# A change to a kernel

A Trainium2 kernel in raw Bass. Each change is traced through the code before it is run; then its result is given, and at the end why.

## The inputs

From the reference program:

~~~python
D_MODEL = 1024
BATCH = 1
SEQ = 256
DEPTH = 2
DEC_BATCH = 8
DEC_SEQ = 4
PAST_LEN = 2048
PAGE_SIZE = 128
MLA_HEADS = 8
Q_LORA = 384
KV_LORA = 256
NOPE_DIM = 64
ROPE_DIM = 32
V_DIM = 64
ROPE_BASE = 10000.0
Q_BLOCK = 128
SSM_HEADS = 8
SSM_HEAD_DIM = 64
SSM_INNER = SSM_HEADS * SSM_HEAD_DIM
SSM_GROUPS = 2
SSM_STATE = 128
SSM_CONV = 4
SSM_CONV_DIM = SSM_INNER + 2 * SSM_GROUPS * SSM_STATE
SSD_CHUNK = 128
MIX_AB_IN = Q_LORA + KV_LORA + ROPE_DIM + SSM_INNER + SSM_CONV_DIM + SSM_HEADS
MIX_AB_OUT = MLA_HEADS * V_DIM + SSM_INNER
CONF_CH = D_MODEL
CONF_K = 31
N_EXPERTS = 16
N_GROUPS = 4
TOP_K = 2
D_EXPERT = 256
DN_ALPHA = (2 * DEPTH) ** 0.25
DN_BETA = (8 * DEPTH) ** -0.25
EPS = 1e-6
kernel_name = 'hybrid_mla_ssd_conformer_moe_step'
~~~

The reference program's inputs, by name, type and shape:

~~~text
x_prompt: float32 [1, 256, 1024]
x_sample: float32 [8, 4, 1024]
cache_ckv: float32 [1, 160, 128, 256]
cache_kpe: float32 [1, 160, 128, 32]
state_ssm: float32 [1, 8, 8, 64, 128]
state_ssm_conv: float32 [1, 8, 3, 1024]
state_conf_conv: float32 [1, 8, 30, 1024]
page_table: int32 [8, 16]
w_in_ab: float32 [1, 1024, 2216]
g_q_norm: float32 [1, 384]
g_kv_norm: float32 [1, 256]
w_uq: float32 [1, 384, 8, 96]
w_uk: float32 [1, 256, 8, 64]
w_uv: float32 [1, 256, 8, 64]
ssm_conv_w: float32 [1, 4, 1024]
ssm_conv_b: float32 [1, 1024]
ssm_dt_bias: float32 [1, 8]
ssm_a_log: float32 [1, 8]
ssm_d: float32 [1, 8]
ssm_norm_g: float32 [1, 512]
w_out_ab: float32 [1, 1024, 1024]
conf_w_in: float32 [1, 1024, 2048]
conf_b_in: float32 [1, 2048]
conf_dw_w: float32 [1, 31, 1024]
conf_dw_b: float32 [1, 1024]
conf_norm_g: float32 [1, 1024]
conf_norm_b: float32 [1, 1024]
conf_w_out: float32 [1, 1024, 1024]
conf_b_out: float32 [1, 1024]
ln_mix_g: float32 [2, 1024]
ln_mix_b: float32 [2, 1024]
ln_ffn_g: float32 [2, 1024]
ln_ffn_b: float32 [2, 1024]
w_router: float32 [1024, 16]
router_bias: float32 [16]
moe_w_gate: float32 [2, 16, 1024, 256]
moe_w_up: float32 [2, 16, 1024, 256]
moe_w_down: float32 [2, 16, 256, 1024]
~~~

## The kernel

This version passes the check below. Parts that the changes do not touch are left out, as marked.

~~~python
from contextlib import ExitStack
import numpy as np
import concourse.bass as bass
from concourse import mybir
F32 = mybir.dt.float32
I32 = mybir.dt.int32
ALU = mybir.AluOpType
ACT = mybir.ActivationFunctionType
AX = mybir.AxisListType.X
P = 128
D = 1024
KC = D // P
SEQ = 256
NB, NS = 8, 4
T = SEQ + NB * NS
TILES = ((0, 128), (128, 128), (256, 32))
H = 8
QL, R, E_PE, VD = 384, 256, 32, 64
NSTATE = 128
NP = 16
NEG = -1.0e30
EPS = 1e-6
ALPHA = 4.0 ** 0.25
SCALE = 96.0 ** -0.5
NE = 16
CAP = 64
MAX_EXTRA = 8
SLOT_ROWS = (NE + MAX_EXTRA) * CAP
NOBODY = 1 << 20
KW = 31
HIST = KW - 1
def const_layout():
    widths = [("ident", P), ("ones", P), ("tri", P), ("tri_strict", P), ("mask_ssd", P), ("mask_q", P),
              ("tri_s", 32), ("blk_s", 32), ("mask_ssd_s", 32), ("bmask", NB), ("mask_new", 64),
              ("cos", 48), ("sin", 48), ("row_of", NE), ("prio16", NE), ("prio4", 4), ("valid", 3),
              ("eps", 1), ("item_thr", 64), ("item_k", MAX_EXTRA)]
    at, cols = 0, {}
    for name, w in widths:
        cols[name] = (at, at + w)
        at += w
    return cols, at
CONST, NCONST = const_layout()
def constants():
    c = np.zeros((P, NCONST), np.float32)
    i = np.arange(P)
    def put(name, value):
        a, b = CONST[name]
        value = np.asarray(value, np.float32)
        c[:value.shape[0], a:b] = value.reshape(value.shape[0], b - a)
# ... lines 50 to 81 left out
    put("item_thr", np.broadcast_to(np.tile(np.arange(1, 5) * CAP, NE), (P, 64)))
    put("item_k", np.broadcast_to(np.arange(MAX_EXTRA), (P, MAX_EXTRA)))
    return c
def param_layout():
    widths = [("g_q", 3), ("conv_w", 32), ("conv_b", 8), ("g_y", 4), ("d_skip", 4), ("dt_bias", 8),
              ("a_log", 8), ("b_in", 16), ("dw_w", 8 * KW), ("dw_b", 8), ("gn", 8), ("bn", 8),
              ("r_bias", NE), ("w_router", KC * NE), ("g_kv", R)]
    at, cols = 0, {}
    for name, w in widths:
        cols[name] = (at, at + w)
        at += w
    return cols, at
PARAM, NPARAM = param_layout()
class Chain:
    def __init__(self, engine, sem):
        self.engine, self.sem, self.count = engine, sem, 0
    def step(self, instruction):
        self.count += 1
        instruction.then_inc(self.sem, 1)
        self.engine.wait_ge(self.sem, self.count)
def hybrid_trunk(nc, a, o):
    ctx = ExitStack()
    with ctx:
        def sb(name, cols, dt=F32):
            return ctx.enter_context(nc.sbuf_tensor(name, [P, cols], dt))
        def sem(name):
            return ctx.enter_context(nc.semaphore(name))
        ps = [ctx.enter_context(nc.psum_tensor(f"bank{i}", [P, 512], F32)) for i in range(8)]
        X = sb("x_tok", 3 * D)[:].rearrange("p (t d) -> p t d", t=3)
        xT_t = sb("x_ch", KC * T)
        XT = xT_t[:].rearrange("p (c t) -> p c t", c=KC)
        ROWS = sb("rows", 2 * D)[:].rearrange("p (r d) -> p r d", r=2)
        C = sb("consts", NCONST)
        PM = sb("params", NPARAM)
        slot_t = sb("slots", 3 * 6144)
        M = sb("mixer", 24472)
        small = sb("small", 640)
        ints = sb("ints", 64, I32)
        def cst(name, rows=P):
            lo, hi = CONST[name]
            return C[0:rows, lo:hi]
        def prm(name):
            lo, hi = PARAM[name]
            return PM[:, lo:hi]
        def at(t, off, *dims):
            n = int(np.prod(dims))
            v = t[:, off:off + n]
            if len(dims) == 1:
                return v
            names = "abcd"[:len(dims)]
            return v.rearrange(f"p ({' '.join(names)}) -> p {' '.join(names)}", **dict(zip(names[1:], dims[1:])))
        ident, ones = cst("ident"), cst("ones")
        WUQN = at(slot_t, 0, 3, 4, P)
        WUQP = at(slot_t, 1536, 3, 256)
        WUK = at(slot_t, 2304, 4, R)
        WUV = at(slot_t, 3328, 2, H * VD)
        CK = at(slot_t, 4352, 3, R)
        CKT = at(slot_t, 5120, 2, T)
        KPT = at(slot_t, 5696, T)
        S1 = 6144
        DX = at(slot_t, S1, 3, 512)
        DXE = at(slot_t, S1 + 1536, 3, 512)
        BTOK = at(slot_t, S1 + 3072, 3, 256)
        BM = at(slot_t, S1 + 3840, NB, 256)
        L = at(slot_t, S1 + 5888, H, T)
        E = at(slot_t, S1 + 8192, 4, T)
        H1 = at(slot_t, S1 + 9344, 512)
        H2 = at(slot_t, S1 + 9856, 512)
        Y = at(slot_t, S1 + 10368, 4, T)
        RG = at(slot_t, S1 + 11520, 2, T)
        WIN = at(M, 0, 4, KC, P)
        WTOK = at(M, 4096, KC, 296)
        H0 = at(M, 0, NB, 512)
        T1 = at(M, 4096, 4, T)
        SQ = at(M, 5248, 4, T)
        TK = at(M, 6464, 3, 296)
        HQ = at(M, 7352, 3, T)
        CAT = at(M, 8216, KC, T)
        QN = at(M, 10520, 4, T)
        QA = at(M, 11672, 2, H, T)
        XP = at(M, 16280, KC, 3 + SEQ)
        XS = at(M, 18352, KC, NB, 7)
        XB = at(M, 18800, KC, T)
        ZT = at(M, 21104, 4, T)
        CS = at(M, 22256, KC, NB * NS)
        QPT = at(M, 22512, 3, 256)
        TMP = at(M, 23280, 4, 128)
        WOUT = at(M, 16280, KC, D)
        QP = at(xT_t, 0, H, T)
        S = at(M, 0, 2080)
        PT = at(M, 2080, NP, P)
        PNT = at(M, 4128, P)
        OS = at(M, 4256, R)
        PP = at(M, 4512, 2, 384)
        PPT = at(M, 5280, 2, 384)
        SS, RK, TDT = small[:, 0:3], small[:, 3:6], at(small, 8, 3, 8)
        DT, DTA, T3 = at(small, 32, 3, 8), at(small, 56, 3, 8), at(small, 80, 3, 8)
        NA = small[:, 104:112]
        ACS, TOE, DEC = small[:, 112:224], small[:, 224:248], small[:, 248:328]
        DTAM = at(small, 328, NB, 8)
        KPE = at(small, 392, 3, 32)
        KT = at(small, 488, 3, 32)
        BST, MV, RST = at(small, 584, 2, 6), small[:, 596:598], small[:, 598:600]
        MXP, RSP = at(small, 600, 2, 4), at(small, 608, 2, 4)
        MXS, RSS = small[:, 616:620], small[:, 620:624]
# ... lines 187 to 189 left out
        ring_ld = [sem(f"ring_ld{i}") for i in range(4)]
# ... lines 191 to 211 left out
            "po_kept"))
        s_mm, s_kept, s_new, s_max, s_exp, sT_mm, sT_kept, so_mm, so_kept, soT_mm, soT_kept = map(sem, (
            "s_mm", "s_kept", "s_new", "s_max", "s_exp", "sT_mm", "sT_kept", "so_mm", "so_kept", "soT_mm", "soT_kept"))
        kv_ld = ring_ld + [sem(f"kv_ld{n}") for n in range(4)]
        v_used, omla_mm, cat_kept, h2_stored, h0_stored, ckv_stored, conv_stored, ld_pages = map(sem, (
            "v_used", "omla_mm", "cat_kept", "h2_stored", "h0_stored", "ckv_stored", "conv_stored", "ld_pages"))
        QAS = at(M, 6464, 2, NB, 32)
        QPS = at(M, 6976, NB, 32)
        pages = sb("pages", NB * NP, I32)
        NCH, ROW = 8, R + E_PE
        PAGES = [at(slot_t, 6144 + n * 8 * ROW, 4, 2, ROW) for n in range(5)] + [
            at(M, 16280 + n * 8 * ROW, 4, 2, ROW) for n in range(3)]
        V_ORDER = ((0, 1, 2, 3, 4, 5, 6, 7), (5, 6, 7, 0, 1, 2, 3, 4))
        KTR = [at(slot_t, 0, 4, 2, 256), ROWS.rearrange("p a (b t) -> p (a b) t", t=256).rearrange("p (j r) t -> p j r t", r=2)]
        KTE = [at(M, 23192, 2, 512), at(M, 10520, 2, 512)]
        def chunk_loaded(g, c):
            before_ = 16 * len(range(c, 15, 4)) if c < 4 else 0
            return before_ + 128 * (g + 1)
        def loads_attention(sp):
# ... lines 231 to 234 left out
            for g in range(2):
                for c in range(NCH):
                    if g == 0 and c == 5:
                        sp.wait_ge(conv_stored, 32)
                        sp.wait_ge(qpT_mm, 5)
                    if g == 1:
                        sp.wait_ge(v_used, c + 1)
                    for half_ in range(2):
# ... lines 243 to 245 left out
                        for n in range(4):
                            sp.dma_start(PAGES[c][:, 2 * half_ + n // 2, n % 2, :],
                                         a["cache"][bass.ds(page[n], 1)].rearrange("a p r -> (a p) r")
                                         ).then_inc(kv_ld[c], 16)
            sp.wait_ge(v_used, NCH + 3)
            sp.dma_start(ROWS[:, 0, :], a["rows"][0]).then_inc(ld_rows, 16)
# ... lines 252 to 319 left out
            def prompt_attention():
                pe.wait_ge(so_kept, 1)
                pe.wait_ge(soT_kept, 1)
                prompt_scores(0)
                prompt_scores(1)
                for h in range(H):
                    if h + 2 < H:
                        prompt_scores(h + 2)
                    prompt_values(h)
                pe.wait_ge(po_kept, H)
                pe.wait_ge(probT_kept, H)
# ... lines 331 to 428 left out
            def exp_head(h):
                i = h % 2
                act.wait_ge(pmax_ready, h + 1)
                if h >= 2:
                    act.wait_ge(probT_mm, h - 1)
                nc.scalar.activation(PP[:, i, 0:P], ps[i][:, 0:P], ACT.Exp, bias=MXP[:, i, 0:1], scale=SCALE,
                                     accum_out=RSP[:, i, 0:1])
                nc.scalar.activation(PP[:, i, P:384], ps[i][:, P:384], ACT.Exp, bias=MXP[:, i, 1:2], scale=SCALE,
                                     accum_out=RSP[:, i, 1:2]).then_inc(pexp_ready, 1)
# ... lines 438 to 451 left out
            def keep_scores(g, m):
                act.wait_ge(s_mm, 9 * g + 2 * m + 2)
                if m == 0 and g:
                    act.wait_ge(sT_mm, 5)
                nc.scalar.mul(S[:, m * 512:(m + 1) * 512], ps[6 + m % 2][:, :], SCALE).then_inc(s_kept, 1)
# ... lines 457 to 487 left out
        def dve_attention(dve, steps):
            V = nc.vector
# ... lines 490 to 516 left out
            def front(h):
                i = h % 2
                dve.wait_ge(pscore_mm, h + 1)
                V.tensor_reduce(MXP[:, i, 0:1], ps[i][:, 0:P], AX, ALU.max)
                steps.step(V.tensor_reduce(MXP[:, i, 1:2], ps[i][:, P:384], AX, ALU.max))
                V.tensor_scalar(MXP[:, i, 0:2], MXP[:, i, 0:2], -SCALE, None, ALU.mult).then_inc(pmax_ready, 1)
            def prompt_attention():
                front(0)
                for h in range(H):
                    i = h % 2
                    if h + 1 < H:
                        front(h + 1)
                    dve.wait_ge(pexp_ready, h + 1)
                    steps.step(V.reciprocal(RSP[:, i, 0:2], RSP[:, i, 0:2]))
                    V.tensor_scalar(PP[:, i, 0:P], PP[:, i, 0:P], RSP[:, i, 0:1], None, ALU.mult)
                    V.tensor_scalar(PP[:, i, P:384], PP[:, i, P:384], RSP[:, i, 1:2], None, ALU.mult
                                    ).then_inc(prob_ready, 1)
# ... lines 534 to 559 left out
        out_mm, res_kept, ln_var, ln_std, ln_done, xt_mm, xt_kept = map(sem, (
            "out_mm", "res_kept", "ln_var", "ln_std", "ln_done", "xt_mm", "xt_kept"))
        x1_stored = sem("x1_stored")
        ln_norm = sem("ln_norm")
        LNS = small[:, 512:572]
        def ln_finished(eng, s, t):
            eng.wait_ge(*((ln_norm, 3 * s + 3) if t == 2 else (ln_done, 2 * s + t + 1)))
        def out_projection(pe, l, lhs, w, t):
            t0, nt = TILES[t]
            for n in range(2):
                for k in range(KC):
                    mm = nc.tensor.matmul(ps[2 * t + n][0:nt, :], lhs[:, k, t0:t0 + nt],
                                          w[:, k, n * 512:(n + 1) * 512], start=(k == 0), stop=(k == KC - 1))
            mm.then_inc(out_mm, 1)
        def ln_dve(dve, steps, s, t, nt):
            V = nc.vector
# ... lines 576 to 580 left out
            steps.step(op)
            V.bn_aggr(mv, st).then_inc(ln_var, 1)
            if t == 2:
                dve.wait_ge(ld_rows, 32 * (s + 1))
                dve.wait_ge(ln_var, 3 * s + 3)
                steps.step(V.scalar_tensor_tensor(x, x, mv[:, 0:1], ROWS[0:nt, 0, :], ALU.subtract, ALU.mult))
            dve.wait_ge(ln_std, 3 * s + t + 1)
# ... lines 588 to 593 left out
        def ln_act(act, s, t):
            nt = TILES[t][1]
            act.wait_ge(ln_var, 3 * s + t + 1)
            nc.scalar.activation(LNS[0:nt, 20 * t + 14:20 * t + 15], LNS[0:nt, 20 * t + 13:20 * t + 14], ACT.Sqrt,
                                 bias=cst("eps", nt)).then_inc(ln_std, 1)
        def ln_pool(pool, s, dst=None, done=None):
            G = nc.gpsimd
            pool.wait_ge(ld_rows, 32 * (s + 1))
            for t, (t0, nt) in enumerate(TILES):
                if t < 2:
                    pool.wait_ge(ln_norm, 3 * s + t + 1)
                    G.tensor_tensor(X[0:nt, t, :], X[0:nt, t, :], ROWS[0:nt, 0, :], ALU.mult).then_inc(pool_step, 1)
                    pool.wait_ge(pool_step, 2 * s + t + 1)
                    G.tensor_tensor(X[0:nt, t, :], X[0:nt, t, :], ROWS[0:nt, 1, :], ALU.add).then_inc(ln_done, 1)
                if dst is not None:
                    ln_finished(pool, s, t)
                    pool.dma_start(dst[t0:t0 + nt], X[0:nt, t, :]).then_inc(done, 16)
        def transposes_x(pe, s, r, t):
            t0, nt = TILES[t]
            ln_finished(pe, s, t)
            if t == 1:
                pe.wait_ge(xt_kept, 3 * r + 1)
            for k in range(KC):
                bank, lo = (ps[0], k * nt) if t == 2 else (ps[6 + k // 4], k % 4 * P)
                mm = nc.tensor.transpose(bank[:, lo:lo + nt], X[0:nt, t, k * P:(k + 1) * P], ident[0:nt, 0:nt])
            mm.then_inc(xt_mm, 1)
        def keep_xt(act, r, t):
            t0, nt = TILES[t]
            act.wait_ge(xt_mm, 3 * r + t + 1)
            if t == 2:
                op = nc.scalar.copy(XT[:, :, t0:t0 + nt], ps[0][:, 0:KC * nt].rearrange("p (k t) -> p k t", k=KC))
            else:
                for n in range(2):
                    op = nc.scalar.copy(XT[:, 4 * n:4 * n + 4, t0:t0 + nt],
                                        ps[6 + n][:, :].rearrange("p (k t) -> p k t", k=4))
            op.then_inc(xt_kept, 1)
        W3 = M[:, 0:6144]
        XGT, HS, HH, HT, YS = (at(M, 6144, 2, KC, 2 * CAP), at(M, 9216, 2, P), at(M, 9472, 2, P), at(M, 9728, 2, P),
                               at(M, 9984, 2, 512))
        XG = at(M, 18432, 2, D)
        RT = M[:, 11008:12288]
        GY = at(M, 12288, 3, 2, D)
        yd = nc.dram_tensor("expert_rows", (SLOT_ROWS, D), F32).ap()
        xd = [nc.dram_tensor(f"x_rows{l}", (T, D), F32).ap() for l in range(2)]
        slots = [nc.dram_tensor(f"slot_tokens{l}", (SLOT_ROWS, 1), I32).ap() for l in range(2)]
        TID, DI = ints[:, 0:3], ints[:, 3:9]
        IDX, IDXX = ints[:, 9:17], ints[0:CAP, 17:17 + MAX_EXTRA]
        XE, XN = ints[:, 25:25 + MAX_EXTRA], ints[:, 33:35]
        tables_ready = sem("tables_ready")
        logit_mm, logit_exp, pick_ready, rank_mm, dest_ready, tok_scattered, xg_zero = map(sem, (
            "logit_mm", "logit_exp", "pick_ready", "rank_mm", "dest_ready", "tok_scattered", "xg_zero"))
        w_ld = [sem(f"w_ld{i}") for i in range(4)]
        gat, ystore = [sem("gat0"), sem("gat1")], [sem("ystore0"), sem("ystore1")]
        idx_ld, xT_mm, xgt_kept, gu_mm, hs_ready, hh_ready, ht_mm, ht_kept, y_mm, ys_kept, gy_ld = map(sem, (
            "idx_ld", "xT_mm", "xgt_kept", "gu_mm", "hs_ready", "hh_ready", "ht_mm", "ht_kept", "y_mm", "ys_kept",
            "gy_ld"))
        EX = [{k: sem(f"extra{l}_{k}") for k in ("w_ld0", "w_ld1", "gat", "pe", "act", "dve", "ystore0", "ystore1")}
              for l in range(2)]
        EXTRA_STEPS = {"xT_mm": ("pe", 4, 1), "gu_mm": ("pe", 4, 2), "ht_mm": ("pe", 4, 3), "y_mm": ("pe", 4, 4),
                       "hs_ready": ("act", 3, 1), "ht_kept": ("act", 3, 2), "ys_kept": ("act", 3, 3),
                       "xgt_kept": ("dve", 2, 1), "hh_ready": ("dve", 2, 2)}
        def wait_extra(eng, l, step, i):
            who, n, k = EXTRA_STEPS[step]
            eng.wait_ge(EX[l][who], i * n + k)
        def w_slot(s):
            return slot_t[:, 6144 * s:6144 * (s + 1)] if s < 3 else W3
        def x_slot(u):
            return W3 if u else M[:, 12288:18432]
        def weights(w):
            return (w[:, 0:4096].rearrange("p (k h f) -> p k h f", k=KC, h=2),
                    w[:, 4096:6144].rearrange("p (h d) -> p h d", h=2))
        def each_item(eng, l, body):
            for u in range(4):
                body(l, 16 * l + u, u)
            with eng.Fori(1, 3) as q:
                for u in range(4):
                    body(l, q * 4 + (16 * l + u), u)
            for u in range(4):
                body(l, 16 * l + 12 + u, u)
        def each_extra(eng, l, body):
            eng.wait_ge(dest_ready, l + 1)
            n_extra = eng.value_load(XN[0:1, l:l + 1], min_val=0, max_val=MAX_EXTRA)
            with eng.If(n_extra > 0):
                body(0, 0)
                with eng.If(n_extra > 1):
                    body(1, 1)
                    with eng.Fori(1, MAX_EXTRA // 2) as q:
                        for u in range(2):
                            with eng.If(q * 2 + u < n_extra):
                                body(q * 2 + u, u)
        def before(N, n):
            return not (isinstance(N, int) and N < n)
        def loads_moe(sp, l):
            src = a["w_moe"]
            if l == 0:
                sp.wait_ge(v_used, 2 * NCH)
                for n in (1, 2):
                    sp.dma_start(w_slot(n), src[0, n]).then_inc(w_ld[n], 16)
                sp.wait_ge(omla_mm, 4)
                sp.wait_ge(ckv_stored, 48)
                sp.dma_start(w_slot(0), src[0, 0]).then_inc(w_ld[0], 16)
                sp.wait_ge(out_mm, 3)
                sp.dma_start(w_slot(3), src[0, 3]).then_inc(w_ld[3], 16)
                first_q = 1
            else:
                loads_conformer(sp)
                sp.wait_ge(out_mm, 6)
                sp.dma_start(w_slot(3), src[1, 3]).then_inc(w_ld[3], 16)
                first_q = 1
            sp.wait_ge(ln_done, 4 * l + 2)
            sp.wait_ge(ln_norm, 6 * l + 3)
            sp.dma_start(ROWS[:, 0, :], a["rows"][2 * l + 1]).then_inc(ld_rows, 16)
            sp.dma_start(ROWS[:, 1, :], a["rows_b"][2 * l + 1]).then_inc(ld_rows, 16)
            with sp.Fori(first_q, 4) as q:
                for u in range(4):
                    sp.wait_ge(y_mm, q * 4 + (16 * l + u - 3))
                    sp.dma_start(w_slot(u), src[l, bass.ds(q * 4 + u, 1)].rearrange("a p f -> (a p) f")
                                 ).then_inc(w_ld[u], 16)
            def body(i, u):
                e = sp.value_load(XE[0:1, bass.ds(i, 1)], min_val=0, max_val=NE - 1)
                if u:
                    sp.wait_ge(y_mm, 16 * (l + 1))
                sp.wait_ge(EX[l]["gat"], i * 16 + 16)
                sp.dma_start(x_slot(u), src[l, bass.ds(e, 1)].rearrange("a p f -> (a p) f")
                             ).then_inc(EX[l][f"w_ld{u}"], 16)
            if l == 0:
                for n in range(3):
                    sp.wait_ge(y_mm, 13 + n)
                    sp.dma_start(w_slot(n), src[1, n]).then_inc(w_ld[n], 16)
            each_extra(sp, l, body)
        def gathered_transposes(pe, xb):
            for k in range(KC):
                mm = nc.tensor.transpose(ps[k // 4][:, k % 4 * P:(k % 4 + 1) * P], XG[:, xb, k * P:(k + 1) * P], ident)
            return mm
        def gate_up(pe, w, xb, b):
            wgu, _ = weights(w)
            for k in range(KC):
                for h in range(2):
                    mm = nc.tensor.matmul(ps[2 + b][64 * h:64 * h + 64, 0:256], XGT[:, xb, k, CAP * b:CAP * b + CAP],
                                          wgu[:, k, h, :], start=(k == 0), stop=(k == KC - 1), skip_group_check=True)
            return mm
        def down(pe, w, b):
            _, wd = weights(w)
            for h in range(2):
                for n in range(2):
                    mm = nc.tensor.matmul(ps[6 + b][64 * n:64 * n + 64, :], HT[:, b, h * 64:h * 64 + 64],
                                          wd[:, h, n * 512:(n + 1) * 512], start=(h == 0), stop=(h == 1),
                                          skip_group_check=True)
            return mm
        def router_products(pe, l, t):
            t0, nt = TILES[t]
            transposes_x(pe, 2 * l, 2 * l, t)
            pe.wait_ge(xt_kept, 6 * l + t + 1)
            wr = prm("w_router").rearrange("p (k e) -> p k e", k=KC)
            for k in range(KC):
                mm = nc.tensor.matmul(ps[1][0:nt, t * NE:(t + 1) * NE], XT[:, k, t0:t0 + nt], wr[:, k, :],
                                      start=(k == 0), stop=(k == KC - 1))
            if t == 2:
                mm.then_inc(logit_mm, 1)
        def products_moe(pe, l):
# ... lines 754 to 760 left out
                mm = nc.tensor.matmul(ps[7][:, 48:64], ones, picks[:, u, :], start=(u == 0), stop=(u == 2))
            mm.then_inc(rank_mm, 1)
            pe.wait_ge(dest_ready, l + 1)
            def transposes(N, u):
                pe.wait_ge(gat[u // 2], (N - u) * 4 + 16)
                if before(N, 2):
                    pe.wait_ge(xgt_kept, N // 2)
                gathered_transposes(pe, u // 2).then_inc(xT_mm, 1)
            def second_half(N, u):
                b = u % 2
                pe.wait_ge(hh_ready, N + 1)
                if before(N, 2):
                    pe.wait_ge(ht_kept, N - 1)
                nc.tensor.transpose(ps[4 + b][:, 0:P], HH[:, b, :], ident).then_inc(ht_mm, 1)
                pe.wait_ge(ht_kept, N + 1)
                if before(N, 2):
                    pe.wait_ge(ys_kept, N - 1)
                down(pe, w_slot(u), b).then_inc(y_mm, 1)
            def item(l, N, u):
                pe.wait_ge(w_ld[u], (N - u) * 4 + 16)
                pe.wait_ge(xgt_kept, (N - u % 2) // 2 + 1)
                if before(N, 2):
                    pe.wait_ge(hh_ready, N - 1)
                gate_up(pe, w_slot(u), u // 2, u % 2).then_inc(gu_mm, 1)
                if u % 2 and not (isinstance(N, int) and N == 16 * l + 15):
                    transposes(N + 1, (u + 1) % 4)
                if not (isinstance(N, int) and N == 16 * l):
                    second_half(N - 1, (u - 1) % 4)
            transposes(16 * l, 0)
            each_item(pe, l, item)
            second_half(16 * l + 15, 3)
            pe.wait_ge(ys_kept, 16 * (l + 1))
            def extra(i, u):
                x = EX[l]
                pe.wait_ge(x["gat"], i * 16 + 16)
                gathered_transposes(pe, u).then_inc(x["pe"], 1)
                pe.wait_ge(x[f"w_ld{u}"], (i - u) * 8 + 16)
                wait_extra(pe, l, "xgt_kept", i)
                gate_up(pe, x_slot(u), 0, 0).then_inc(x["pe"], 1)
                wait_extra(pe, l, "hh_ready", i)
                nc.tensor.transpose(ps[4][:, 0:P], HH[:, 0, :], ident).then_inc(x["pe"], 1)
                wait_extra(pe, l, "ht_kept", i)
                down(pe, x_slot(u), 0).then_inc(x["pe"], 1)
            each_extra(pe, l, extra)
        def act_moe(act, steps, l):
# ... lines 806 to 809 left out
            nc.scalar.activation(lg[0:32, 2, :], ps[1][0:32, 32:48], ACT.Exp, scale=-1.0).then_inc(logit_exp, 1)
            def silu(b):
                return nc.scalar.activation(HS[:, b, :], ps[2 + b][:, 0:P], ACT.Silu)
            def keep_ht(b):
                return nc.scalar.copy(HT[:, b, :], ps[4 + b][:, 0:P])
            def keep_y(b, to):
                return nc.scalar.copy(YS[:, to, :], ps[6 + b][:, :])
            def store_y(row, b, done):
                for n in range(2):
                    act.dma_start(yd[bass.ds(row, CAP), n * 512:(n + 1) * 512], YS[64 * n:64 * n + 64, b, :]
                                  ).then_inc(done, 16)
            def second_half(N, u):
                b = u % 2
                act.wait_ge(ht_mm, N + 1)
                if before(N, 2):
                    act.wait_ge(y_mm, N - 1)
                keep_ht(b).then_inc(ht_kept, 1)
                act.wait_ge(y_mm, N + 1)
                if before(N, 2):
                    act.wait_ge(ystore[b], (N - u % 2) * 16)
                keep_y(b, b).then_inc(ys_kept, 1)
                act.wait_ge(ys_kept, N + 1)
                store_y((N - 16 * l) * CAP, b, ystore[b])
            def item(l, N, u):
                act.wait_ge(gu_mm, N + 1)
                if before(N, 2):
                    act.wait_ge(hh_ready, N - 1)
                silu(u % 2).then_inc(hs_ready, 1)
                if not (isinstance(N, int) and N == 16 * l):
                    second_half(N - 1, (u - 1) % 4)
            act.wait_ge(tok_scattered, 96 * (l + 1))
            act.dma_start(IDX, slots[l][0:NE * CAP].rearrange("(n p) o -> p (n o)", p=P),
                          allow_slow_non_contiguous=True).then_inc(idx_ld, 16)
            act.dma_start(IDXX, slots[l][NE * CAP:].rearrange("(n p) o -> p (n o)", p=CAP),
                          allow_slow_non_contiguous=True).then_inc(idx_ld, 16)
            each_item(act, l, item)
            second_half(16 * l + 15, 3)
            def extra(i, u):
                x = EX[l]
                wait_extra(act, l, "gu_mm", i)
                silu(0).then_inc(x["act"], 1)
                wait_extra(act, l, "ht_mm", i)
                keep_ht(0).then_inc(x["act"], 1)
                wait_extra(act, l, "y_mm", i)
                if before(i, 2):
                    act.wait_ge(x[f"ystore{u}"], (i - u) * 16)
                keep_y(0, u).then_inc(x["act"], 1)
                wait_extra(act, l, "ys_kept", i)
                store_y(i * CAP + NE * CAP, u, x[f"ystore{u}"])
            act.wait_ge(ystore[0], 256 * (l + 1))
            act.wait_ge(ystore[1], 256 * (l + 1))
            each_extra(act, l, extra)
        def dve_moe(dve, steps, l):
            V = nc.vector
# ... lines 864 to 869 left out
            RK_ = t3(520)
            D12 = RT[:, 568:574].rearrange("p (t k) -> p t k", t=3)
            big = lambda x: x.unsqueeze(2)
            if l:
                dve.wait_ge(conv_stored, 64)
            V.memset(EXPL, 0.0).then_inc(xg_zero, 1)
            dve.wait_ge(logit_exp, l + 1)
# ... lines 877 to 889 left out
            def first_largest(values, out, prio, n, tmp, tmp3):
                steps.step(V.tensor_reduce(tmp3, values, AX, ALU.max))
                steps.step(V.tensor_tensor(tmp, values, big(tmp3).to_broadcast([P, 3, n]), ALU.is_equal))
                steps.step(V.tensor_tensor(tmp, tmp, prio.unsqueeze(1).to_broadcast([P, 3, n]), ALU.mult))
                steps.step(V.tensor_reduce(tmp3, tmp, AX, ALU.max))
                steps.step(V.tensor_tensor(out, tmp, big(tmp3).to_broadcast([P, 3, n]), ALU.is_equal))
# ... lines 896 to 919 left out
            FL = RT[:, 600:664].rearrange("p (e j) -> p e j", e=NE)
            EXT, CUM, BASE = RT[:, 664:680], RT[:, 680:696], RT[:, 696:712]
# ... lines 922 to 949 left out
            steps.step(op)
            def keep_xgt(xb):
                for n in range(2):
                    op = V.tensor_copy(XGT[:, xb, 4 * n:4 * n + 4], ps[n][:, :].rearrange("p (k s) -> p k s", k=4))
                return op
            def gate(b):
                return V.tensor_tensor(HH[:, b, :], HS[:, b, :], ps[2 + b][:, P:256], ALU.mult)
            def keep(N, u):
                dve.wait_ge(xT_mm, N // 2 + 1)
                if before(N, 4):
                    dve.wait_ge(gu_mm, N - 2)
                keep_xgt(u // 2).then_inc(xgt_kept, 1)
            def item(l, N, u):
                if u % 2 and not (isinstance(N, int) and N == 16 * l + 15):
                    keep(N + 1, (u + 1) % 4)
                dve.wait_ge(hs_ready, N + 1)
                if before(N, 2):
                    dve.wait_ge(ht_mm, N - 1)
                gate(u % 2).then_inc(hh_ready, 1)
            keep(16 * l, 0)
            each_item(dve, l, item)
            def extra(i, u):
                x = EX[l]
                wait_extra(dve, l, "xT_mm", i)
                keep_xgt(0).then_inc(x["dve"], 1)
                wait_extra(dve, l, "hs_ready", i)
                gate(0).then_inc(x["dve"], 1)
            each_extra(dve, l, extra)
            for t, (t0, nt) in enumerate(TILES):
# ... lines 979 to 984 left out
        def pool_moe(pool, l):
            G = nc.gpsimd
            pool.wait_ge(out_mm, 3 * (l + 1))
            if l == 0:
                G.memset(XG, 0.0).then_inc(zeroed, 1)
                pool.wait_ge(zeroed, 2)
                for n in range(4):
                    pool.dma_start(yd[NE * CAP + n * P:NE * CAP + (n + 1) * P], XG[:, n % 2, :]).then_inc(tables_ready, 16)
                pool.wait_ge(tables_ready, 112)
            pool.wait_ge(tables_ready, 112)
# ... lines 995 to 1003 left out
            def gather(b, rows, idx, done):
                pool.indirect_dma_start(out=XG[0:rows, b, :], out_offset=None, in_=xd[l],
                                        in_offset=bass.IndirectOffsetOnAxis(ap=idx, axis=0),
                                        bounds_check=T - 1, oob_is_err=False).then_inc(done, 16)
            for n in range(NE // 2):
                if n >= 2:
                    pool.wait_ge(xT_mm, 8 * l + n - 1)
                gather(n % 2, P, IDX[:, n:n + 1], gat[n % 2])
            n_extra = pool.value_load(XN[0:1, l:l + 1], min_val=0, max_val=MAX_EXTRA)
            x = EX[l]
            def extras_from(i):
                with pool.If(n_extra > i):
                    if i:
                        pool.wait_ge(x["gat"], 16 * i)
                    if i < 2:
                        pool.wait_ge(xT_mm, 8 * l + 7 + i)
                    else:
                        pool.wait_ge(x["pe"], 4 * (i - 1))
                    gather(i % 2, CAP, IDXX[:, i:i + 1], x["gat"])
                    if i + 1 < MAX_EXTRA:
                        extras_from(i + 1)
                    pool.wait_ge(x[f"ystore{i % 2}"], 32 * (i // 2 + 1))
            extras_from(0)
            pool.wait_ge(ystore[0], 256 * (l + 1))
            pool.wait_ge(ystore[1], 256 * (l + 1))
            for t, (t0, nt) in enumerate(TILES):
                for k in range(2):
# ... lines 1031 to 1050 left out
        def act_layer_out(act, steps, l):
            for t in range(3):
                ln_act(act, 2 * l, t)
                keep_xt(act, 2 * l, t)
            act_moe(act, steps, l)
            for t in range(3):
                ln_act(act, 2 * l + 1, t)
        def dve_layer_out(dve, steps, l):
            V = nc.vector
# ... lines 1060 to 1074 left out
        def pool_layer_out(pool, store, l):
            if l == 0:
                for n in range(2):
                    pool.dma_start(slots[n], a["nobody"]).then_inc(tables_ready, 16)
                pool.dma_start(TID, a["token_ids"]).then_inc(tables_ready, 16)
            ln_pool(pool, 2 * l, xd[l], x1_stored)
            pool_moe(pool, l)
            if l == 0:
                ln_pool(pool, 1)
            else:
                ln_pool(pool, 3, o["y"], stored)
                n_stored[0] += 3
        CWO = at(M, 0, KC, D)
        VP = at(M, 8192, KC, HIST + SEQ)
        VS = at(M, 10480, KC, HIST + NS, NB)
        CV = at(M, 12656, KC, T)
        CQ = at(M, 14960, KC, T)
        PE_TAPS = 9
        DIAG = at(M, 14960, 2, PE_TAPS, P)
        PROD = at(M, 18432, 4, NB, NS, KW)
        CW = at(M, 18432, 4, KC, P)
        MU, RC = M[:, 22528:22816], M[:, 22816:23104]
        BOUT = M[:, 23104:24128]
        SG = at(M, 17264, 2, T)
# ... lines 1099 to 1101 left out
        def loads_conformer(sp):
            sp.wait_ge(gy_ld, 96)
            for n in range(16):
                if n == 4:
                    sp.wait_ge(ln_norm, 6)
                    sp.wait_ge(zeroed, 3)
                    sp.dma_start(VS[:, :, 0:HIST, :], a["conf_hist"]).then_inc(ld_hist, 16)
                if n >= 4:
                    sp.wait_ge(glu_mm, n - 3)
                sp.dma_start(CW[:, n % 4], a["w_conf"][n // 2 + 8 * (n % 2)]).then_inc(ring_ld[n % 4], 16)
            sp.dma_start(CWO, a["w_conf_out"]).then_inc(ld_wout, 16)
            sp.wait_ge(ln_done, 4)
            sp.wait_ge(ln_norm, 6)
            sp.dma_start(ROWS[:, 0, :], a["rows"][2]).then_inc(ld_rows, 16)
            sp.dma_start(ROWS[:, 1, :], a["rows_b"][2]).then_inc(ld_rows, 16)
            sp.dma_start(BOUT, a["rows"][4]).then_inc(ld_wout, 16)
# ... lines 1118 to 1150 left out
            def diagonals(k):
                for j in range(PE_TAPS):
                    tap = KW - PE_TAPS + j
                    op = nc.scalar.activation(DIAG[:, k % 2, j, :], ident, ACT.Copy, scale=dw[:, k, tap:tap + 1])
                op.then_inc(diag_ready, 1)
# ... lines 1156 to 1176 left out
        def dve_conformer(dve, steps):
            V = nc.vector
# ... lines 1179 to 1182 left out
            def glu(k):
                dve.wait_ge(sig_ready, k + 1)
                b = ps[(2 * k) % 8]
                V.scalar_tensor_tensor(VP[:, k, HIST:], b[:, 0:SEQ], bi[:, k:k + 1], SG[:, k % 2, 0:SEQ], ALU.add, ALU.mult)
                V.scalar_tensor_tensor(VS[:, k, HIST:, :], b[:, SEQ:T].rearrange("p (b s) -> p s b", s=NS), bi[:, k:k + 1],
                                       SG[:, k % 2, SEQ:T].rearrange("p (b s) -> p s b", s=NS), ALU.add, ALU.mult
                                       ).then_inc(v_ready, 1)
            def tap(k, j):
                cp = CV[:, k, 0:SEQ]
                if j == 0:
                    return V.tensor_scalar(cp, VP[:, k, 0:SEQ], dw[:, k, 0:1], prm("dw_b")[:, k:k + 1], ALU.mult, ALU.add)
                return V.scalar_tensor_tensor(cp, VP[:, k, j:j + SEQ], dw[:, k, j:j + 1], cp, ALU.mult, ALU.add)
# ... lines 1195 to 1226 left out
        def pool_conformer(pool, store):
            G = nc.gpsimd
# ... lines 1229 to 1274 left out
            def latents():
                pe.wait_ge(sq_ready, 6)
                for k in range(3):
                    mm = nc.tensor.matmul(ps[7][:, 0:T], ones, SQ[:, k, :], start=(k == 0), stop=(k == 2))
                mm.then_inc(sum_mm, 1)
                pe.wait_ge(kv_ready, 1)
                pe.wait_ge(tok_kept, 3)
                for t, (t0, nt) in enumerate(TILES):
                    for r in range(2):
                        nc.tensor.transpose(ps[4 + r][:, t0:t0 + nt], CK[0:nt, t, r * P:(r + 1) * P], ident[0:nt, 0:nt])
                    mm = nc.tensor.transpose(ps[6][0:32, t0:t0 + nt], KPE[0:nt, t, :], ident[0:nt, 0:nt])
                mm.then_inc(kvT_mm, 1)
            def log_decays():
                pe.wait_ge(dtA_ready, 1)
                pe.wait_ge(std_ready, 2)
                b = ps[7]
                for c in range(2):
                    nc.tensor.matmul(b[:, 8 * c:8 * c + 8], cst("tri"), DTA[:, c, :], start=True, stop=True)
                    nc.tensor.matmul(b[:, 16 + 8 * c:24 + 8 * c], ones, DTA[:, c, :], start=True, stop=True)
                nc.tensor.matmul(b[:, 32:96], ones[0:32, :], DTAM[0:32].rearrange("p b h -> p (b h)"), start=True, stop=True)
                nc.tensor.matmul(b[0:32, 96:104], cst("tri_s", 32), DTA[0:32, 2, :], start=True, stop=True)
                nc.tensor.matmul(b[0:32, 104:112], cst("blk_s", 32), DTA[0:32, 2, :], start=True,
                                 stop=True).then_inc(kvT_mm, 1)
# ... lines 1298 to 1448 left out
        def _(dve):
            steps = Chain(dve, dve_step)
            V = nc.vector
# ... lines 1452 to 1575 left out
        def _(pool):
            G = nc.gpsimd
# ... lines 1578 to 1583 left out
            def store(dst, src, done=None):
                if done is None:
                    n_stored[0] += 1
                pool.dma_start(dst, src).then_inc(stored if done is None else done, 16)
# ... lines 1588 to 1616 left out
INPUTS = [("x", (T, D)), ("xT", (P, KC, T)), ("w_tok", (P, KC, 296)), ("w_ch", (15, P, KC, P)), ("consts", (P, NCONST)),
# ... lines 1618 to 1622 left out
OUTPUTS = [("y", (T, D)), ("ckv_p", (SEQ, R)), ("kpe_p", (SEQ, E_PE)), ("ssm_p", (P, 512)), ("sconv_p", (P, KC, 3)),
           ("cconv_p", (P, KC, HIST)), ("ckv_s", (32, R)), ("kpe_s", (32, E_PE)), ("ssm_s", (P, NB, 512)),
           ("sconv_s", (P, KC, NB, 3)), ("cconv_s", (P, KC, HIST, NB))]
INT_INPUTS = ("pages", "nobody", "token_ids")
# ... lines 1627 to 1655 left out
    down = v["moe_w_down"].reshape(2, NE, 2, P, D).transpose(0, 1, 3, 2, 4).reshape(2, NE, P, 2048)
# ... lines 1657 to 1672 left out
def kernel(**inputs):
# ... lines 1674 to 1678 left out
    for name, shape in INPUTS:
        arrays[f"in_{name}"] = np.ascontiguousarray(laid[name].reshape(shape))
        dt = I32 if name in INT_INPUTS else F32
        a[name] = nc.dram_tensor(f"in_{name}", shape, dt, kind="ExternalInput").ap()
    for name, shape in OUTPUTS:
        o[name] = nc.dram_tensor(f"out_{name}", shape, F32, kind="ExternalOutput").ap()
# ... lines 1685 to 1696 left out
~~~

## The check

Each version is built for the chip and then run in the instruction-level simulator with its race detector on. The run must end, and the outputs must be finite and agree with the reference within bounds. A version can fail by a data race, a semaphore race, a deadlock, NaN or inf, wrong values, a read of memory that it has not written, or a refusal by the build. The simulator fills memory that was never written with NaN and refuses most reads of bytes that still belong to an earlier tile.

## Change 1, to the kernel above

~~~diff
--- before.py
+++ after.py
@@ -212,7 +212,8 @@
             "po_kept"))
         s_mm, s_kept, s_new, s_max, s_exp, sT_mm, sT_kept, so_mm, so_kept, soT_mm, soT_kept = map(sem, (
             "s_mm", "s_kept", "s_new", "s_max", "s_exp", "sT_mm", "sT_kept", "so_mm", "so_kept", "soT_mm", "soT_kept"))
-        kv_ld = ring_ld + [sem(f"kv_ld{n}") for n in range(4)]
+        slot_ld = [sem(f"slot_ld{n}") for n in range(6)]
+        kv_ld = ring_ld + slot_ld[0:4]
         v_used, omla_mm, cat_kept, h2_stored, h0_stored, ckv_stored, conv_stored, ld_pages = map(sem, (
             "v_used", "omla_mm", "cat_kept", "h2_stored", "h0_stored", "ckv_stored", "conv_stored", "ld_pages"))
         QAS = at(M, 6464, 2, NB, 32)
@@ -627,12 +628,12 @@
                     op = nc.scalar.copy(XT[:, 4 * n:4 * n + 4, t0:t0 + nt],
                                         ps[6 + n][:, :].rearrange("p (k t) -> p k t", k=4))
             op.then_inc(xt_kept, 1)
-        W3 = M[:, 0:6144]
-        XGT, HS, HH, HT, YS = (at(M, 6144, 2, KC, 2 * CAP), at(M, 9216, 2, P), at(M, 9472, 2, P), at(M, 9728, 2, P),
-                               at(M, 9984, 2, 512))
-        XG = at(M, 18432, 2, D)
-        RT = M[:, 11008:12288]
-        GY = at(M, 12288, 3, 2, D)
+        NW = 6
+        HS, HH, HT, YS = (at(M, 6144, 2, P), at(M, 6400, 2, P), at(M, 6656, 2, P), at(M, 6912, 2, 512))
+        RT = M[:, 7936:9216]
+        XG = at(M, 9216, 2, D)
+        GY = at(M, 12184, 3, 2, D)
+        XGT = at(xT_t, 0, 2, KC, 2 * CAP)
         yd = nc.dram_tensor("expert_rows", (SLOT_ROWS, D), F32).ap()
         xd = [nc.dram_tensor(f"x_rows{l}", (T, D), F32).ap() for l in range(2)]
         slots = [nc.dram_tensor(f"slot_tokens{l}", (SLOT_ROWS, 1), I32).ap() for l in range(2)]
@@ -642,7 +643,7 @@
         tables_ready = sem("tables_ready")
         logit_mm, logit_exp, pick_ready, rank_mm, dest_ready, tok_scattered, xg_zero = map(sem, (
             "logit_mm", "logit_exp", "pick_ready", "rank_mm", "dest_ready", "tok_scattered", "xg_zero"))
-        w_ld = [sem(f"w_ld{i}") for i in range(4)]
+        w_ld = slot_ld
         gat, ystore = [sem("gat0"), sem("gat1")], [sem("ystore0"), sem("ystore1")]
         idx_ld, xT_mm, xgt_kept, gu_mm, hs_ready, hh_ready, ht_mm, ht_kept, y_mm, ys_kept, gy_ld = map(sem, (
             "idx_ld", "xT_mm", "xgt_kept", "gu_mm", "hs_ready", "hh_ready", "ht_mm", "ht_kept", "y_mm", "ys_kept",
@@ -655,21 +656,17 @@
         def wait_extra(eng, l, step, i):
             who, n, k = EXTRA_STEPS[step]
             eng.wait_ge(EX[l][who], i * n + k)
-        def w_slot(s):
-            return slot_t[:, 6144 * s:6144 * (s + 1)] if s < 3 else W3
+        def w_slot(n):
+            n = n % NW
+            return slot_t[:, 6144 * n:6144 * (n + 1)] if n < 3 else M[:, (0, 18328, 12184)[n - 3]:][:, 0:6144]
+        def w_loaded(l, n):
+            pages_ = chunk_loaded(1, 4) if n % NW < 4 else 0
+            return pages_ + 16 * (l * len(range(n % NW, NE, NW)) + n // NW + 1)
         def x_slot(u):
-            return W3 if u else M[:, 12288:18432]
+            return w_slot(15) if u else w_slot(5)
         def weights(w):
             return (w[:, 0:4096].rearrange("p (k h f) -> p k h f", k=KC, h=2),
                     w[:, 4096:6144].rearrange("p (h d) -> p h d", h=2))
-        def each_item(eng, l, body):
-            for u in range(4):
-                body(l, 16 * l + u, u)
-            with eng.Fori(1, 3) as q:
-                for u in range(4):
-                    body(l, q * 4 + (16 * l + u), u)
-            for u in range(4):
-                body(l, 16 * l + 12 + u, u)
         def each_extra(eng, l, body):
             eng.wait_ge(dest_ready, l + 1)
             n_extra = eng.value_load(XN[0:1, l:l + 1], min_val=0, max_val=MAX_EXTRA)
@@ -685,41 +682,41 @@
             return not (isinstance(N, int) and N < n)
         def loads_moe(sp, l):
             src = a["w_moe"]
+            def load(layer, n):
+                sp.dma_start(w_slot(n), src[layer, n]).then_inc(w_ld[n % NW], 16)
             if l == 0:
                 sp.wait_ge(v_used, 2 * NCH)
-                for n in (1, 2):
-                    sp.dma_start(w_slot(n), src[0, n]).then_inc(w_ld[n], 16)
+                load(0, 1)
+                load(0, 2)
                 sp.wait_ge(omla_mm, 4)
                 sp.wait_ge(ckv_stored, 48)
-                sp.dma_start(w_slot(0), src[0, 0]).then_inc(w_ld[0], 16)
-                sp.wait_ge(out_mm, 3)
-                sp.dma_start(w_slot(3), src[0, 3]).then_inc(w_ld[3], 16)
-                first_q = 1
+                load(0, 0)
             else:
                 loads_conformer(sp)
-                sp.wait_ge(out_mm, 6)
-                sp.dma_start(w_slot(3), src[1, 3]).then_inc(w_ld[3], 16)
-                first_q = 1
+            sp.wait_ge(out_mm, 3 * l + 3)
+            load(l, 3)
+            sp.wait_ge(ln_var, 6 * l + 3)
+            load(l, 4)
+            if l:
+                sp.wait_ge(conv_stored, 64)
+            load(l, 5)
             sp.wait_ge(ln_done, 4 * l + 2)
             sp.wait_ge(ln_norm, 6 * l + 3)
             sp.dma_start(ROWS[:, 0, :], a["rows"][2 * l + 1]).then_inc(ld_rows, 16)
             sp.dma_start(ROWS[:, 1, :], a["rows_b"][2 * l + 1]).then_inc(ld_rows, 16)
-            with sp.Fori(first_q, 4) as q:
-                for u in range(4):
-                    sp.wait_ge(y_mm, q * 4 + (16 * l + u - 3))
-                    sp.dma_start(w_slot(u), src[l, bass.ds(q * 4 + u, 1)].rearrange("a p f -> (a p) f")
-                                 ).then_inc(w_ld[u], 16)
+            for n in range(NW, NE):
+                sp.wait_ge(y_mm, 16 * l + n - NW + 1)
+                load(l, n)
             def body(i, u):
                 e = sp.value_load(XE[0:1, bass.ds(i, 1)], min_val=0, max_val=NE - 1)
-                if u:
-                    sp.wait_ge(y_mm, 16 * (l + 1))
+                sp.wait_ge(y_mm, 16 * l + (16 if u else 12))
                 sp.wait_ge(EX[l]["gat"], i * 16 + 16)
                 sp.dma_start(x_slot(u), src[l, bass.ds(e, 1)].rearrange("a p f -> (a p) f")
                              ).then_inc(EX[l][f"w_ld{u}"], 16)
             if l == 0:
                 for n in range(3):
                     sp.wait_ge(y_mm, 13 + n)
-                    sp.dma_start(w_slot(n), src[1, n]).then_inc(w_ld[n], 16)
+                    load(1, n)
             each_extra(sp, l, body)
         def gathered_transposes(pe, xb):
             for k in range(KC):
@@ -761,34 +758,35 @@
                 mm = nc.tensor.matmul(ps[7][:, 48:64], ones, picks[:, u, :], start=(u == 0), stop=(u == 2))
             mm.then_inc(rank_mm, 1)
             pe.wait_ge(dest_ready, l + 1)
-            def transposes(N, u):
-                pe.wait_ge(gat[u // 2], (N - u) * 4 + 16)
-                if before(N, 2):
+            def transposes(n):
+                N, xb = 16 * l + n, n // 2 % 2
+                pe.wait_ge(gat[xb], 16 * (N // 4 + 1))
+                if N:
                     pe.wait_ge(xgt_kept, N // 2)
-                gathered_transposes(pe, u // 2).then_inc(xT_mm, 1)
-            def second_half(N, u):
-                b = u % 2
+                gathered_transposes(pe, xb).then_inc(xT_mm, 1)
+            def second_half(n):
+                N, b = 16 * l + n, n % 2
                 pe.wait_ge(hh_ready, N + 1)
-                if before(N, 2):
+                if N >= 2:
                     pe.wait_ge(ht_kept, N - 1)
                 nc.tensor.transpose(ps[4 + b][:, 0:P], HH[:, b, :], ident).then_inc(ht_mm, 1)
                 pe.wait_ge(ht_kept, N + 1)
-                if before(N, 2):
+                if N >= 2:
                     pe.wait_ge(ys_kept, N - 1)
-                down(pe, w_slot(u), b).then_inc(y_mm, 1)
-            def item(l, N, u):
-                pe.wait_ge(w_ld[u], (N - u) * 4 + 16)
-                pe.wait_ge(xgt_kept, (N - u % 2) // 2 + 1)
-                if before(N, 2):
+                down(pe, w_slot(n), b).then_inc(y_mm, 1)
+            transposes(0)
+            for n in range(NE):
+                N = 16 * l + n
+                pe.wait_ge(w_ld[n % NW], w_loaded(l, n))
+                pe.wait_ge(xgt_kept, N // 2 + 1)
+                if N >= 2:
                     pe.wait_ge(hh_ready, N - 1)
-                gate_up(pe, w_slot(u), u // 2, u % 2).then_inc(gu_mm, 1)
-                if u % 2 and not (isinstance(N, int) and N == 16 * l + 15):
-                    transposes(N + 1, (u + 1) % 4)
-                if not (isinstance(N, int) and N == 16 * l):
-                    second_half(N - 1, (u - 1) % 4)
-            transposes(16 * l, 0)
-            each_item(pe, l, item)
-            second_half(16 * l + 15, 3)
+                gate_up(pe, w_slot(n), n // 2 % 2, n % 2).then_inc(gu_mm, 1)
+                if n % 2 and n + 1 < NE:
+                    transposes(n + 1)
+                if n:
+                    second_half(n - 1)
+            second_half(NE - 1)
             pe.wait_ge(ys_kept, 16 * (l + 1))
             def extra(i, u):
                 x = EX[l]
@@ -818,32 +816,32 @@
                 for n in range(2):
                     act.dma_start(yd[bass.ds(row, CAP), n * 512:(n + 1) * 512], YS[64 * n:64 * n + 64, b, :]
                                   ).then_inc(done, 16)
-            def second_half(N, u):
-                b = u % 2
+            def second_half(n):
+                N, b = 16 * l + n, n % 2
                 act.wait_ge(ht_mm, N + 1)
-                if before(N, 2):
+                if N >= 2:
                     act.wait_ge(y_mm, N - 1)
                 keep_ht(b).then_inc(ht_kept, 1)
                 act.wait_ge(y_mm, N + 1)
-                if before(N, 2):
-                    act.wait_ge(ystore[b], (N - u % 2) * 16)
+                if N >= 2:
+                    act.wait_ge(ystore[b], N // 2 * 32)
                 keep_y(b, b).then_inc(ys_kept, 1)
                 act.wait_ge(ys_kept, N + 1)
-                store_y((N - 16 * l) * CAP, b, ystore[b])
-            def item(l, N, u):
-                act.wait_ge(gu_mm, N + 1)
-                if before(N, 2):
-                    act.wait_ge(hh_ready, N - 1)
-                silu(u % 2).then_inc(hs_ready, 1)
-                if not (isinstance(N, int) and N == 16 * l):
-                    second_half(N - 1, (u - 1) % 4)
+                store_y(n * CAP, b, ystore[b])
             act.wait_ge(tok_scattered, 96 * (l + 1))
             act.dma_start(IDX, slots[l][0:NE * CAP].rearrange("(n p) o -> p (n o)", p=P),
                           allow_slow_non_contiguous=True).then_inc(idx_ld, 16)
             act.dma_start(IDXX, slots[l][NE * CAP:].rearrange("(n p) o -> p (n o)", p=CAP),
                           allow_slow_non_contiguous=True).then_inc(idx_ld, 16)
-            each_item(act, l, item)
-            second_half(16 * l + 15, 3)
+            for n in range(NE):
+                N = 16 * l + n
+                act.wait_ge(gu_mm, N + 1)
+                if N >= 2:
+                    act.wait_ge(hh_ready, N - 1)
+                silu(n % 2).then_inc(hs_ready, 1)
+                if n:
+                    second_half(n - 1)
+            second_half(NE - 1)
             def extra(i, u):
                 x = EX[l]
                 wait_extra(act, l, "gu_mm", i)
@@ -954,20 +952,21 @@
                 return op
             def gate(b):
                 return V.tensor_tensor(HH[:, b, :], HS[:, b, :], ps[2 + b][:, P:256], ALU.mult)
-            def keep(N, u):
+            def keep(n):
+                N = 16 * l + n
                 dve.wait_ge(xT_mm, N // 2 + 1)
-                if before(N, 4):
+                if N >= 4:
                     dve.wait_ge(gu_mm, N - 2)
-                keep_xgt(u // 2).then_inc(xgt_kept, 1)
-            def item(l, N, u):
-                if u % 2 and not (isinstance(N, int) and N == 16 * l + 15):
-                    keep(N + 1, (u + 1) % 4)
+                keep_xgt(n // 2 % 2).then_inc(xgt_kept, 1)
+            keep(0)
+            for n in range(NE):
+                N = 16 * l + n
+                if n % 2 and n + 1 < NE:
+                    keep(n + 1)
                 dve.wait_ge(hs_ready, N + 1)
-                if before(N, 2):
+                if N >= 2:
                     dve.wait_ge(ht_mm, N - 1)
-                gate(u % 2).then_inc(hh_ready, 1)
-            keep(16 * l, 0)
-            each_item(dve, l, item)
+                gate(n % 2).then_inc(hh_ready, 1)
             def extra(i, u):
                 x = EX[l]
                 wait_extra(dve, l, "xT_mm", i)
~~~

### Trace

1. Hunks in order.
   - Semaphores: `slot_ld` has six entries. `kv_ld` takes `slot_ld[0:4]` for chunks 4 to 7.
   - Layout in M, by column: HS 6144, HH 6400, HT 6656, YS 6912, RT 7936 to 9216, XG 9216 to 11264, GY 12184 to 18328. XGT moves to `xT_t` 0 to 2048.
   - `w_ld = slot_ld`.
   - `w_slot`: slots 0 to 2 in `slot_t`, 3 at M 0, 4 at M 18328, 5 at M 12184. `w_loaded` is new, `x_slot` becomes slot 5 or slot 3, and `each_item` is removed.
   - `loads_moe`: six-deep prefetch, unrolled.
   - PE, ACT and DVE item loops are unrolled.

2. Bounds. M has 24472 columns and 18328 + 6144 = 24472, so slot 4 ends exactly at the end. Slot 5 ends at 18328, where slot 4 starts. YS is 6912 + 1024 = 7936, RT's start. XGT is 2·8·128 = 2048 of `xT_t`'s 8·288 = 2304. During the item loop, slots 3 to 5, HS to YS, RT and XG are disjoint. GY equals slot 5 exactly. No tensor grows, and two semaphores fewer are used.

3. Can the shared semaphores be met by the wrong increments? Chunks 4 to 7 each receive 2 groups of 8 DMAs of 16, which is 256. `chunk_loaded(1, 4)` is 0 + 128·2 = 256, added for `n % NW < 4`. Weight loads 1 and 2 follow `v_used, 2 * NCH`, hence all pages have been consumed. Loads 0 and 3 come later on the same sequencer. Item 0 waits 272, item 6 waits 288, item 12 waits 304. Slots 4 and 5 start from 0: item 4 waits 16 and item 10 waits 32. For l=1, slot 0 adds `len(range(0,16,6))` = 3, giving 320. Slot 4 has 2 earlier loads, so item 20 waits 48. All counts match.

4. Can two loads be in flight on one of these semaphores? Load n waits `y_mm, 16 * l + n - NW + 1`. For n=6 that is 1, so item 0 is down. For n=15 it is 10, so item 9 of slot 3 is down. PE had waited for the previous load before each. Across layers, `load(1, n)` waits 13 + n, and the last users of slots 0, 1, 2 are items 12, 13, 14, finished at 13, 14, 15. One load per semaphore at a time.

5. Early loads at l=0. Slot 3 waits out_mm 3, as before. Slots 4 and 5 lie over WOUT (16280 to 24472), QA, XB, ZT and page chunks. The out projection is PE's last reader, and `ln_var` 3 comes after it. The stores of XP and XS are covered by `conv_stored, 32`, awaited earlier in `loads_attention`.

6. Early loads at l=1. Slot 3 covers CWO, last read at out_mm 6. Slot 4 covers CW, PROD, MU, RC and BOUT. `ln_var` 9 is posted by `bn_aggr` of tile 2, after the statistics and so after the residual with BOUT. Slot 5 covers the VS tail 12184 to 12656, CV, CQ and SG. The VS store is closed by `sp.wait_ge(conv_stored, 64)`. Could these waits deadlock the row loads? `bn_aggr` of tile 2 precedes the wait on `ld_rows`, whose DMAs are issued earlier in `loads_conformer` or `loads_attention`. There is no cycle there.

7. XGT over XT: does the first DVE copy overwrite live router input? `keep(0)` waits xT_mm 1. PE posts that after the router products and its waits on `xt_kept`. The Trainium skill's TensorE page says matmuls start and complete in program order, so the XT reads are over. In the other direction, ACT's next `keep_xt` waits on `xt_mm` from a PE transpose behind every gate_up that read XGT, extras included. PE waited for the DVE copies as well. Closed by that chain.

8. XG at 9216 in l=0 lies over CAT (8216 to 10520), QN and KTE[1]. Pool's memset waits `out_mm, 3`, and the out projection is CAT's last reader. In l=1 it lies over VP and VS. A gather needs IDX, which follows `tok_scattered`, then `dest_ready`, and DVE posts that only after `conv_stored, 64`. Rows skipped as out of bounds keep finite VP or VS values.

9. RT at 7936 lies over HQ's end and CAT in l=0, and over CWO's tail and VP in l=1. DVE enters `dve_moe` after residuals that depend on out_mm, and for l=1 it waits `conv_stored, 64`. The ACT logit lines (806 to 809) are left out, so the wait before ACT writes there is not printed.

10. RT against the conformer after l=0. Of `ln_norm`, `ln_pool(pool, 1)` waits only 4 and 5. A padding memset of VP on Pool could then meet DVE reading RT for tile 2. VP heads start at 8192, 8478, 8764 and 9050. If 30 columns each, these are RT offsets 256 to 286, 542 to 572, 828 to 858 and 1114 to 1144. D12 at 568 to 574 touches the second range, but by its use with DI it appears to be a destination consumed before the scatter. Where the gates lie, the tile 2 combine, and the waits in `pool_conformer` are all left out. No race follows from printed lines, though some doubt stays here.

11. Unrolled loops, old value against new. `gat` was (N−u)·4+16 and is 16·(N//4+1): at N=6 both are 32, at N=16 both 80. `ystore` was (N−u%2)·16 and is N//2·32: at N=7, 96 and 96. `xgt_kept` at N=5: 3 and 3. `keep` at N=4 waits gu_mm 2, so items 0 and 1 have released XGT buffer 0. At N=30 it waits 28, so items 26 and 27 are done. PSUM banks and halves are unchanged.

12. Removed blocks. `each_item` carried no waits of its own. `before` is still defined and used by `extra` in `act_moe`. The old `first_q` loop's waits are replaced as in step 4.

13. Extras. `x_slot(0)` is slot 5, whose last item is 11. `wait_ge(y_mm, 16 * l + 12)` covers it. `x_slot(1)` is 15 % 6 = 3, last item 15, covered by 16(l+1). Load i≥2 also waits gather i, and Pool holds that until `x["pe"]` reaches 4(i−1), so extra i−2 is down. GY gathers follow the ystore waits and each extra's ystore, so slot 5 is idle by then.

14. Conformer after l=0. CW at 18432 enters slot 4 after `gy_ld, 96`, when item 10 and all others are long done. CWO enters slot 3 after the same wait. The history load into VS overlaps GY at 12184 to 12656 and waits `ln_norm, 6`, after DVE has combined GY.

15. Weighing. Counts, bounds and reuse waits all close on printed lines. The riskiest new accesses are XGT over XT, closed by `dve.wait_ge(xT_mm, N // 2 + 1)`, and slot 5 over VS, closed by `conv_stored, 64`. The residual doubt is RT under VP in step 10, a possible data race resting on unseen lines. The forecast is that the version passes.

Verdict before the run: it passes the check (chance of passing: 75 in 100).

### Result

The version passed the check.

## Why change 1 passed

A near version failed with a data race:

~~~text
RaceCondition: Single-core race (core 0)
WRITE(mixer) without proper synchronization with prior op READ(mixer) that updates conv_stored to 64, but this WRITE only waited on conv_stored >= 32. Both are SDMA packets (numbered per (queue, engine) ring, over the whole run, in the order their producers registered them): prior is packets on SWDGE queue 0 (qPoolDynamic) engines 0,1,2,3,4,5,6,7,8,9,10,11,12,13,14,15 (#42 on engine 0); current is packets on HWDGE queue of SP (qSPDynamicHW) engines 0,1,2,3,4,5,6,7,8,9,10,11,12,13,14,15 (#199 on engine 0): different DMA queues, and nothing but a waited semaphore orders packets across queues. Re [cut]
[cut]
~~~

From that version to this one:

~~~diff
--- before.py
+++ after.py
@@ -659,5 +659,5 @@
         def w_slot(n):
             n = n % NW
-            return slot_t[:, 6144 * n:6144 * (n + 1)] if n < 3 else M[:, (0, 12184, 18328)[n - 3]:][:, 0:6144]
+            return slot_t[:, 6144 * n:6144 * (n + 1)] if n < 3 else M[:, (0, 18328, 12184)[n - 3]:][:, 0:6144]
         def w_loaded(l, n):
             pages_ = chunk_loaded(1, 4) if n % NW < 4 else 0
@@ -696,6 +696,8 @@
             sp.wait_ge(out_mm, 3 * l + 3)
             load(l, 3)
+            sp.wait_ge(ln_var, 6 * l + 3)
             load(l, 4)
-            sp.wait_ge(ln_var, 6 * l + 3)
+            if l:
+                sp.wait_ge(conv_stored, 64)
             load(l, 5)
             sp.wait_ge(ln_done, 4 * l + 2)
~~~

The weakest place is the layer 1 prefetch at column 12184 of `M`. `VS` holds 8·34·8 = 2176 columns, 10480 to 12656, so a weight slot at 12184 covers its last 472. Pool's queue stores conformer history and raises `conv_stored` to 64.

In the passing version that range is slot 5. `if l: sp.wait_ge(conv_stored, 64)` stands before `load(l, 5)`. Slot 4, now at 18328, waits `ln_var` 9 and misses `VS`.

The near version put slot 4 at 12184 and issued it straight after `out_mm` 6. SP's only wait on that semaphore was the 32 in `loads_attention`. The message says this: a `mixer` WRITE on SP's queue "only waited on conv_stored >= 32" against a Pool-queue READ. It names no columns. That the pair is `load(1, 4)` and the `VS` store is likely, since no early slot touches `VP` (8192 to 10480).

The deciding rule is in the message and the DMA page: only a waited completion semaphore orders DMAs on different queues. `out_mm` says nothing about the store.

Before the change, slot 3 was at 0 to 6144. The extras' slot at 12288 was loaded only after `EX[l]["gat"]`, behind DVE's `dve.wait_ge(conv_stored, 64)`.

The trace in hindsight. Step 6 decided it: it placed the `VS` tail, 12184 to 12656, under slot 5 and closed it with `conv_stored` 64. 

Steps 5, 6, 9, 10 and 14 lean partly on left-out lines: which stores `conv_stored` 32 covers, the residual that reads `BOUT`, ACT's wait before it writes RT, Pool's padding of `VP`, and the combine out of `GY`. The pass settles the doubts of steps 9 and 10 for the checker: it found no race on RT over `VP`. It settles nothing about the chip.

To carry over. When a DMA prefetch is moved earlier or its slot is moved onto a buffer that another queue is storing from, intersect the column ranges and check that the issuing engine waits for that store's full completion count, or for something that comes behind such a wait on another engine; here the wait on the compute semaphore `out_mm`, with no such wait behind it, does not cover the store.
